# A change to a kernel

A Trainium2 kernel in raw Bass. Each change is traced through the code before it is run; then its result is given, and at the end why.

## The inputs

From the reference program:

~~~python
D_MODEL = 1024
BATCH = 1
SEQ = 256
DEPTH = 4
CHUNK = 64
N_MIXERS = 3
HEAD_DIM = 64
N_HEADS = D_MODEL // HEAD_DIM
FOX_BLOCK = 128
B_LEFT_CHUNKS = 8
REL_CLIP = 128
C_KV_HEADS = N_HEADS // 8
C_GROUP = N_HEADS // C_KV_HEADS
C_WINDOW = 128
C_LEFT_CHUNKS = C_WINDOW // CHUNK - 1
ROPE_THETA = 10000.0
D_FF = 2816
CONV_WIDTH = 3
PLE_DIM = 256
EPS = 1e-6
FORGET_BIAS = 4.0
N_A = (DEPTH + 2) // 3
N_B = (DEPTH + 1) // 3
N_C = DEPTH // 3
kernel_name = "hybrid_streaming_fox_relpos_swa_convffn"
_drawn_inputs = setup_inputs
def setup_inputs(seed: int = 0) -> dict:
    key = jax.random.key(seed)
    ks = jax.random.split(key, 24)
    f32 = jnp.float32
    D = D_MODEL
    nrm = lambda k, shape, s: jax.random.normal(k, shape, f32) * s
    gain = lambda k, shape: 1.0 + 0.05 * jax.random.normal(k, shape, f32)
    c_cols = D + 2 * C_KV_HEADS * HEAD_DIM
    return {
        "x": nrm(ks[0], (BATCH, SEQ, D), 1.0),
        "p": nrm(ks[1], (DEPTH, BATCH, SEQ, PLE_DIM), 1.0),
        "attn_norm": gain(ks[2], (DEPTH, D)),
        "w_in_a": nrm(ks[3], (N_A, D, 3 * D + N_HEADS), D ** -0.5),
        "b_f": FORGET_BIAS + 0.5 * jax.random.normal(ks[4], (N_A, N_HEADS), f32),
        "qn_a": gain(ks[5], (N_A, HEAD_DIM)),
        "kn_a": gain(ks[6], (N_A, HEAD_DIM)),
        "w_in_b": nrm(ks[7], (N_B, D, 3 * D), D ** -0.5),
        "rel_bias": nrm(ks[8], (N_B, 2 * REL_CLIP + 1, N_HEADS), 0.5),
        "qn_b": gain(ks[9], (N_B, HEAD_DIM)),
        "kn_b": gain(ks[10], (N_B, HEAD_DIM)),
        "w_in_c": nrm(ks[11], (N_C, D, c_cols), D ** -0.5),
        "sinks": nrm(ks[12], (N_C, N_HEADS), 0.5),
        "qn_c": gain(ks[13], (N_C, HEAD_DIM)),
        "kn_c": gain(ks[14], (N_C, HEAD_DIM)),
        "w_o": nrm(ks[15], (DEPTH, D, D), D ** -0.5),
        "ffn_norm": gain(ks[16], (DEPTH, D)),
        "w_up": nrm(ks[17], (DEPTH, D, 2 * D_FF), D ** -0.5),
        "conv_w": nrm(ks[18], (DEPTH, CONV_WIDTH, 2 * D_FF), CONV_WIDTH ** -0.5),
        "conv_b": nrm(ks[19], (DEPTH, 2 * D_FF), 0.01),
        "w_down": nrm(ks[20], (DEPTH, D_FF, D), D_FF ** -0.5),
        "ple_norm": gain(ks[21], (DEPTH, D)),
        "w_ple_gate": nrm(ks[22], (DEPTH, D, D), D ** -0.5),
        "w_ple_proj": nrm(ks[23], (DEPTH, PLE_DIM, D), PLE_DIM ** -0.5),
    }
def setup_inputs(seed=0):
    import zlib
    import numpy as np
    out = dict(_drawn_inputs(seed))
    spreads = {}
    factors = {'qn_a': 3.612,
     'kn_a': 4.14,
     'qn_b': 8.0,
     'kn_b': 8.0,
     'sinks': 8.0,
     'qn_c': 8.0,
     'kn_c': 8.0,
     'conv_b': 4.768,
     'ple_norm': 3.917}
    for name, (base, spread) in spreads.items():
        noise = np.random.default_rng([zlib.crc32(name.encode()), seed]).standard_normal(out[name].shape)
        drawn = base * np.exp(spread * noise) if base else spread * noise
        out[name] = __import__('jax').numpy.asarray(drawn.astype(out[name].dtype))
    for name, factor in factors.items():
        out[name] = (out[name] * factor).astype(out[name].dtype)
    return out
~~~

## The kernel

This version passes the check below. Parts that the changes do not touch are left out, as marked.

~~~python
from contextlib import ExitStack
import concourse.bass as bass
from concourse import mybir
import numpy as np
F32 = mybir.dt.float32
F32R = mybir.dt.float32r
ALU = mybir.AluOpType
ACT = mybir.ActivationFunctionType
AX = mybir.AxisListType
P = 128
D = 1024
SEQ = 256
DEPTH = 4
TT = SEQ // P
KC = D // P
HEADS = 16
HD = 64
D_FF = 2816
FC = D_FF // P
PLE = 256
EPS = 1e-6
CHUNK = 64
BIG = 1.0e30
FOX, REL, SWA = 0, 1, 2
MIXER = [i % 3 for i in range(DEPTH)]
UNIT = 2048
HALF = UNIT // 2
RING = 4
RAW = 4
IN_UNITS = {FOX: 12, REL: 12, SWA: 5}
ROW_UNITS = 4
DOWN_UNITS = FC // 2
DOWN_TAIL = 3
FIRST_IN, FIRST_O, FIRST_PLE, FIRST_UP, FIRST_DOWN, FIRST_GATE = [], [], [], [], [], []
# ... lines 35 to 43 left out
UNITS = _u
BLOCKS = {
# ... lines 46 to 49 left out
SEQUENCE = {m: [(0, 0), (1, 0), (0, 1), (1, 1)] + [(i, t) for i in range(2, len(b)) for t in range(TT)]
            for m, b in BLOCKS.items()}
FIRST_BLOCK = [sum(len(BLOCKS[m]) for m in MIXER[:i]) for i in range(DEPTH)]
ITEMS = {m: [s for s in SEQUENCE[m] if b[s[0]][0] != "v"] for m, b in BLOCKS.items()}
VS = {m: [s for s in SEQUENCE[m] if "v" in b[s[0]][0]] for m, b in BLOCKS.items()}
FIRST_ITEM = [sum(len(ITEMS[m]) for m in MIXER[:i]) for i in range(DEPTH)]
FIRST_V = [sum(len(VS[m]) for m in MIXER[:i]) for i in range(DEPTH)]
C_MASKF, C_MASKW, C_MASKB, C_SEL, C_COS, C_SIN, C_END = np.cumsum([0, SEQ, SEQ, 64, HEADS, 64, 128]).tolist()
S_GAIN, S_SINK, S_END = np.cumsum([0, DEPTH * 2 * HD, HEADS]).tolist()
CUM_LO = 32
PAIRS = HEADS // 2
LAG = {FOX: 1, REL: 1, SWA: 2}
EARLY_PIECES = {FOX: 8, REL: 8, SWA: 3}
STEP_PIECES = {FOX: {0: (8, 9), 1: (10, 11), 2: (12,), 3: (13,), 4: (14,), 5: (15,)}, SWA: {0: (3,)}}
STEP_PIECES[REL] = STEP_PIECES[FOX]
ITEMS_AFTER_PIECE = {FOX: {1: (2,), 3: (3,), 6: (4,), 7: (5,)}, SWA: {0: (2,), 1: (3,)}}
ITEMS_AFTER_PIECE[REL] = ITEMS_AFTER_PIECE[FOX]
STEP_ITEMS = {FOX: {1: (6, 7)}, REL: {1: (6, 7)}, SWA: {2: (4,), 3: (5,)}}
RSTD_ORDER = {FOX: range(8), REL: range(8), SWA: (0, 2, 1, 3, 4, 5)}
STEP_O = {FOX: {6: ((0, 0),), 7: ((1, 0),), 8: ((0, 1), (1, 1))},
          SWA: {6: ((0, 0),), 8: ((1, 0), (0, 1)), 9: ((1, 1),), 10: ((2, 0),)}}
STEP_O[REL] = STEP_O[FOX]
O_TAIL = {FOX: ((2, 0), (2, 1), (3, 0), (3, 1)), SWA: ((2, 1), (3, 0), (3, 1))}
O_TAIL[REL] = O_TAIL[FOX]
BEFORE_STEP_V = {FOX: {2: (1,)}, REL: {2: (1,)}, SWA: {}}
STEP_V = {FOX: {1: (0,), 4: (2,), 5: (3,)}, SWA: {}}
STEP_V[REL] = STEP_V[FOX]
STEP_SPLITS = {FOX: {1: (16,), 2: (17, 18), 3: (19,), 4: (20,), 5: (21,), 6: (22,), 7: (23,)},
               SWA: {1: (8,), 2: (9,)}}
STEP_SPLITS[REL] = STEP_SPLITS[FOX]
LAST_UNIT = [u for L in range(DEPTH) for u in (FIRST_PLE[L] - 1, FIRST_GATE[L] - 1, FIRST_GATE[L] + ROW_UNITS - 1)]
def last_block(m):
    return len(BLOCKS[m]) - 1
def item_heads(m, block):
    return 2 if BLOCKS[m][block][0] == "kv" else 8
def pieces(m):
    return [(i, g, t) for i in range(2, len(BLOCKS[m])) for g in range(BLOCKS[m][i][2]) for t in range(TT)]
class Chain:
    def __init__(self, engine, sem):
        self.engine, self.sem, self.n = engine, sem, 0
    def inc(self, ins):
        ins.then_inc(self.sem, 1)
        self.n += 1
    def wait(self):
        self.engine.wait_ge(self.sem, self.n)
def over_units(engine, first, count, body, peel=False):
    turns = count // RING
    def call(j, i):
        u = first + j
        half = lambda q: ((2 * u + q) % RAW, (2 * u + q) // RAW + 1 + (0 if i is None else i * (2 * RING // RAW)))
        body(u if i is None else i * RING + u, u % RING, half, j if i is None else i * RING + j)
    for j in range(RING if peel else 0):
        call(j, None)
    with engine.Fori(int(peel), turns) as i:
        for j in range(RING):
            call(j, i)
    for j in range(turns * RING, count):
        call(j, None)
def half_of(u):
    return lambda q: ((2 * u + q) % RAW, (2 * u + q) // RAW + 1)
def trunk(nc, weights, x_in, p_in, gains, smalls, gainT_in, bf_in, conv, wf_in, rel_in, ident_in, consts_in, out):
    with ExitStack() as ctx:
        sb = lambda name, shape, dt=F32, c=ctx: c.enter_context(nc.sbuf_tensor(name, shape, dt))
        sem = lambda name: ctx.enter_context(nc.semaphore(name))
# ... lines 114 to 126 left out
        ctx.enter_context(nc.sbuf_tensor("pad", [P, 8], F32))
# ... lines 128 to 145 left out
            gT_hi = sb("gT_hi", [P, FC, SEQ], F32R, ffn)
            gT_lo = sb("gT_lo", [P, FC, SEQ], F32R, ffn)
            gate_c = sb("gate_c", [P, 2, SEQ], F32, ffn)
            up_c = sb("up_c", [P, 2, SEQ], F32, ffn)
# ... lines 150 to 175 left out
        SC = {FOX: 4, REL: 4, SWA: 6}
# ... lines 177 to 179 left out
        def sc(m, h):
            slot = h % SC[m]
            return sc_tok[:, slot, :] if slot < 4 else sc_gain[:, slot - 4, :]
        psum = ctx.enter_context(nc.psum_tensor("bank", [P, 8, 512], F32))
# ... lines 184 to 193 left out
        def in_bank(i, t):
            return acc[2 * t + i] if i < 2 else acc[2 + t] if i == 3 else acc[t]
        def item_bank(m, i):
            if m == SWA and i >= 4:
                return acc[i - 4]
            return aux[i - 2] if 2 <= i < 4 else aux[2 + i % 2]
        def rstd_count(L, i):
            return FIRST_ITEM[L] + RSTD_ORDER[MIXER[L]].index(i) + 1
        def value_bank(pair):
            return aux[2 + pair % 2]
        def pt_bank(h):
            return acc[2 + h % 2]
        def up_banks(L, slot):
            b = 4 + 2 * ((slot - FIRST_UP[L]) % 2)
            return psum[:, b:b + 2, :]
        o_banks = [acc[0], acc[1], aux[0], aux[1]]
        ple_banks = [aux[2], aux[3], acc[2], acc[3]]
        def row_bank(n, t, b):
            return (o_banks if n % 3 == 1 else acc)[2 * t + b]
# ... lines 213 to 281 left out
        silu_done = sem("silu_done")
        prod_done = sem("prod_done")
        gT_hi_ready = sem("gT_hi_ready")
        gT_ready = sem("gT_ready")
# ... lines 286 to 293 left out
        def wait_tile(engine, update, t, b):
            if b == 0:
                engine.wait_ge(half_done, 2 * update + t + 1)
            elif t == 0:
                engine.wait_ge(tile_done, update + 1)
            else:
                engine.wait_ge(unit_used, LAST_UNIT[update] + 1)
        def wait_block(engine, L, i, t):
            if t == 0:
                engine.wait_ge(in_done, FIRST_BLOCK[L] + i + 1)
            else:
                engine.wait_ge(unit_used, FIRST_IN[L] + sum(b[2] for b in BLOCKS[MIXER[L]][:i + 1]))
        def group(L, name):
            return {"o": range(FIRST_O[L], FIRST_O[L] + ROW_UNITS),
                    "down": range(FIRST_GATE[L] - DOWN_TAIL, FIRST_GATE[L]),
                    "gate": range(FIRST_GATE[L], FIRST_GATE[L] + ROW_UNITS)}[name]
        def item_cols(m, n):
            return item_heads(m, ITEMS[m][n][0]) * HD
        def item_place(m, n):
            kind, c, _ = BLOCKS[m][ITEMS[m][n][0]]
            return ((qT_hi, qT_lo) if kind == "q" else (kT_hi, kT_lo)) + (4 * c, 2 if kind == "kv" else 4)
        def item_gain(L, i):
            which = 0 if BLOCKS[MIXER[L]][ITEMS[MIXER[L]][i][0]][0] == "q" else 1
            return gainT[:, L, which:which + 1]
# ... lines 318 to 343 left out
        def _(act):
            own = Chain(act, act_own)
            def split_hi(u, slot, half, first=False, halves=(0, 1)):
                for q in halves:
                    raw, loads = half(q)
                    act.wait_ge(raw_landed[raw], loads * 16)
                    if not first and q == halves[0]:
                        act.wait_ge(unit_used, u - (RING - 1))
                    nc.scalar.activation(w_hi[:, slot, q * HALF:(q + 1) * HALF], w_raw[:, raw, :], ACT.Copy).then_inc(hi_ready, 1)
            def split_next(u):
                if u + RING < UNITS:
                    split_hi(u + RING, u % RING, half_of(u + RING))
            def split_half(first, j):
                u = first + j // 2 + RING
                split_hi(u, u % RING, half_of(u), halves=(j % 2,))
            def later(half):
                return lambda q: (half(q)[0], half(q)[1] + 2 * RING // RAW)
            def split_looped(u, slot, half, k):
                split_hi(u + RING, slot, later(half))
            def square(n, t):
                for b in range(2):
                    c = slice(b * 512, (b + 1) * 512)
                    if n:
                        act.wait_ge(x_ready, 4 * (n - 1) + 2 * t + b + 1)
                    elif b == 0:
                        act.wait_ge(x_landed[t], 16)
                    ins = nc.scalar.activation(tok[:, t, c], x[:, t, c], ACT.Square, scale=D ** -0.5,
                                               accum_out=ssq[:, t, b:b + 1])
                ins.then_inc(ssq_ready, 1)
            def round_hT(n, t):
                for b in range(2):
                    act.wait_ge(tr_done, 4 * n + 2 * t + b + 1)
                    nc.scalar.activation(hT_hi[:, 4 * b:4 * b + 4, t * P:(t + 1) * P],
                                         row_bank(n, t, b)[:, :].rearrange("p (c s) -> p c s", c=4),
                                         ACT.Copy).then_inc(hT_hi_ready, 1)
            def sigmoids(L, t):
                for b in range(2):
                    wait_tile(act, 3 * L + 2, t, b)
                    nc.scalar.activation(tok[:, t, b * 512:(b + 1) * 512], acc[2 * t + b][:, :],
                                         ACT.Sigmoid).then_inc(sg_ready, 1)
            def norm(n, units, before=None, between=None):
                units = list(units)
                if before:
                    before(0)
                    split_half(units[0], 0)
                    square(n, 0)
                    split_half(units[0], 1)
                    split_next(units[1])
                else:
                    square(n, 0)
                    for u in units[:-2]:
                        split_next(u)
                round_hT(n, 0)
                if before:
                    before(1)
                if units[:-2]:
                    split_next(units[-2])
                square(n, 1)
                if between:
                    split_next(units[-1])
                    between()
                    round_hT(n, 1)
                else:
                    split_next(units[-1])
                    round_hT(n, 1)
# ... lines 409 to 416 left out
            act.wait_ge(small_landed, 80)
            nc.scalar.activation(wf_hi[:], wf_raw[:], ACT.Copy).then_inc(wf_hi_ready, 1)
            nc.scalar.activation(nsink[:], sink, ACT.Copy, scale=-1.0).then_inc(sink_ready, 1)
            act.wait_ge(consts_landed, 16)
            nc.scalar.activation(sel[:], sel_raw, ACT.Copy).then_inc(sel_ready, 1)
            for L in range(DEPTH):
                m = MIXER[L]
                item0, v0 = FIRST_ITEM[L], FIRST_V[L]
                act.wait_ge(p_landed, 16 * (L + 1))
                nc.scalar.activation(p_hi[:], p_raw[:], ACT.Copy).then_inc(ps_hi, 1)
                def copy_items(*items):
                    for i in items:
                        n = item0 + i
                        act.wait_ge(qk_tr, n + 1)
                        hi, _, c, k = item_place(m, i)
                        t = ITEMS[m][i][1]
                        nc.scalar.activation(hi[:, c:c + k, t * P:(t + 1) * P],
                                             item_bank(m, i)[:, 0:k * P].rearrange("p (c s) -> p c s", c=k),
                                             ACT.Copy, scale=1.0 if m == SWA else item_gain(L, i)).then_inc(qkT_hi_ready, 1)
                def evacuate_item(i):
                    blk, t = ITEMS[m][i]
# ... lines 438 to 440 left out
                    if n >= 3:
                        act.wait_ge(qk_tr, n - 2)
                    nc.scalar.activation(qn[:, n % 3, 0:cols], src[:, 0:cols], ACT.Copy).then_inc(raw_ready, 1)
                    if n:
                        act.wait_ge(hsum_ready, n)
# ... lines 446 to 452 left out
                def evacuate_v(j):
                    blk, t = VS[m][j]
                    c = BLOCKS[m][blk][1]
                    wait_block(act, L, blk, t)
                    nc.scalar.activation(v_hi[:, t, c * 512:(c + 1) * 512], in_bank(blk, t)[:, :], ACT.Copy).then_inc(v_hi_ready, 1)
                def gate_logs():
                    act.wait_ge(f_z, L // 3 + 1)
                    own.inc(nc.scalar.activation(fe[:], fz[:], ACT.Abs))
                    own.wait()
                    own.inc(nc.scalar.activation(fe[:], fe[:], ACT.Exp, scale=-1.0))
                    own.wait()
                    nc.scalar.activation(fe[:], fe[:], ACT.Ln, bias=1.0).then_inc(f_ln, 1)
                def round_cum():
                    act.wait_ge(cum_sum, L // 3 + 1)
                    act.wait_ge(cum_zero, 1)
                    nc.scalar.activation(cum[HD:HD + HEADS, :], fz[:], ACT.Copy)
                    nc.scalar.activation(cum[0:HEADS, :], fz[:], ACT.Copy).then_inc(cum_hi_ready, 1)
                if L == 0:
                    act.wait_ge(gainT_ready, 3)
# ... lines 472 to 506 left out
                def exps(h):
                    g = HEADS * L + h
                    for qb in range(2):
                        c0, c1 = (0, P) if qb == 0 else (P, 3 * P)
                        if m == SWA:
                            act.wait_ge(max_ready, h // 2 + 1)
                        else:
                            act.wait_ge(s_min, 2 * g + qb + 1)
                        nc.scalar.activation(sc(m, h)[:, c0:c1], sc(m, h)[:, c0:c1], ACT.Exp,
                                             bias=nmax[:, qb, h:h + 1], scale=qr[:, qb, h:h + 1] if m == SWA else -1.0,
                                             accum_out=den[:, qb, h:h + 1]).then_inc(p_ready, 1)
                def sink_exps(pair):
                    act.wait_ge(esum_ready, pair + 1)
                    hs = slice(2 * pair, 2 * pair + 2)
                    nc.scalar.activation(esink[:, :, hs], esink[:, :, hs], ACT.Exp).then_inc(esink_ready, 1)
                def round_pT(h):
                    g = HEADS * L + h
                    pair = h // 2
                    act.wait_ge(pt_done, g + 1)
                    if PAIRS * L + pair >= 2:
                        act.wait_ge(pv_done, PAIRS * L + pair - 1)
                    nc.scalar.activation(pT_hi[:, pair % 2, h % 2, :], pt_bank(h)[:, 0:3 * P], ACT.Copy).then_inc(pt_hi_ready, 1)
                def round_o(pair):
                    act.wait_ge(pv_done, PAIRS * L + pair + 1)
                    if m != SWA:
                        act.wait_ge(unit_used, FIRST_IN[L] + (11 if pair < 4 else 12))
                    else:
                        act.wait_ge(unit_used, FIRST_IN[L] + 5)
                    for e in range(2):
                        r = slice(e * HD, (e + 1) * HD)
                        ins = nc.scalar.activation(hT_hi[r, pair, :], value_bank(pair)[r, e * SEQ:(e + 1) * SEQ], ACT.Copy)
                    ins.then_inc(o_hi_ready, 1)
# ... lines 539 to 555 left out
                        evacuate_item(5)
                    for j in STEP_V[m].get(s, ()):
                        evacuate_v(j)
                    if m != SWA and LAG[m] <= s < PAIRS + LAG[m]:
                        round_pT(2 * (s - LAG[m]))
                        round_pT(2 * (s - LAG[m]) + 1)
                    copy_items(*STEP_ITEMS[m].get(s, ()))
                    for j in STEP_SPLITS[m].get(s, ()):
                        split_half(first, j)
                    if s == PAIRS + 1:
                        split_next(FIRST_O[L])
                n1 = 3 * L + 1
                split_next(FIRST_O[L] + 1)
                split_next(FIRST_O[L] + 2)
                square(n1, 0)
                square(n1, 1)
                act.wait_ge(ple_first, L + 1)
                for b in range(2):
                    nc.scalar.activation(pp[:, 0, b * 512:(b + 1) * 512], ple_banks[b][:, :], ACT.Copy).then_inc(pp_first, 1)
                round_hT(n1, 0)
                split_half(FIRST_O[L] + 3, 0)
                round_hT(n1, 1)
                split_half(FIRST_O[L] + 3, 1)
                split_next(FIRST_PLE[L])
                def up_unit(u, slot, half, k):
                    b = slot % 2
                    act.wait_ge(unit_used, u + 1)
                    if not isinstance(k, int) or FC * L + k >= 1:
                        act.wait_ge(up_sum, k + FC * L)
                    nc.scalar.activation(cross_c[:], up_banks(L, slot)[:, :, SEQ:2 * SEQ], ACT.Copy).then_inc(cross_out, 1)
                    split_hi(u + RING, slot, later(half), halves=(0,))
                    act.wait_ge(up_sum, k + (FC * L + 1))
                    c = conv_sb[:, L, k, :]
                    if not isinstance(k, int) or FC * L + k >= 2:
                        act.wait_ge(gT_ready, k + (FC * L - 1))
                    nc.scalar.activation(gate_c[:, b, :], both_c[:, 0, :], ACT.Identity,
                                         bias=c[:, 3:4], scale=c[:, 2:3]).then_inc(conv_first, 1)
                    nc.scalar.activation(up_c[:, b, :], both_c[:, 1, :], ACT.Identity,
                                         bias=c[:, 7:8], scale=c[:, 6:7]).then_inc(conv_first, 1)
                    split_hi(u + RING, slot, later(half), halves=(1,))
                    act.wait_ge(conv_done, k + (FC * L + 1))
                    nc.scalar.activation(gate_c[:, b, :], gate_c[:, b, :], ACT.Silu).then_inc(silu_done, 1)
                    act.wait_ge(prod_done, k + (FC * L + 1))
                    nc.scalar.activation(gT_hi[:, k, :], gate_c[:, b, :], ACT.Copy).then_inc(gT_hi_ready, 1)
                act.preload_act_table(ACT.Silu)
                over_units(act, FIRST_UP[L], FC, up_unit, peel=L == 0)
                over_units(act, FIRST_DOWN[L], DOWN_UNITS - DOWN_TAIL, split_looped)
                norm(3 * L + 2, group(L, "down"))
                act.preload_act_table(ACT.Sigmoid)
                if L + 1 < DEPTH:
                    norm(3 * L + 3, group(L, "gate"), before=lambda t: sigmoids(L, t))
                else:
                    sigmoids(L, 0)
                    sigmoids(L, 1)
        @block.vector
        def _(dve):
            own = Chain(dve, dve_own)
            def split_lo(u, slot, half, halves=(0, 1)):
                for q in halves:
                    dve.wait_ge(hi_ready, u * 2 + (q + 1))
                    cols = slice(q * HALF, (q + 1) * HALF)
                    nc.vector.tensor_tensor(w_lo[:, slot, cols], w_raw[:, half(q)[0], :], w_hi[:, slot, cols].bitcast(F32),
                                            ALU.subtract).then_inc(lo_ready, 1)
            def split_next(u):
                if u + RING < UNITS:
                    split_lo(u + RING, u % RING, half_of(u + RING))
            def split_half(first, j):
                u = first + j // 2 + RING
                split_lo(u, u % RING, half_of(u), halves=(j % 2,))
            def split_looped(u, slot, half, k):
                split_lo(u + RING, slot, half)
            def add_tile(n, t):
                for b in range(2):
                    c = slice(b * 512, (b + 1) * 512)
                    wait_tile(dve, n - 1, t, b)
                    nc.vector.tensor_tensor(x[:, t, c], x[:, t, c], row_bank(n, t, b)[:, :], ALU.add).then_inc(x_ready, 1)
            def add_gated(L, t):
                for b in range(2):
                    c = slice(b * 512, (b + 1) * 512)
                    dve.wait_ge(sg_ready, 4 * L + 2 * t + b + 1)
                    if t == 0 and b == 0:
                        dve.wait_ge(pp_first, 2 * (L + 1))
                        dve.wait_ge(pp_second, 2 * (L + 1))
                    own.inc(nc.vector.tensor_tensor(tok[:, t, c], tok[:, t, c], pp[:, t, c], ALU.mult))
                    own.wait()
                    nc.vector.tensor_tensor(x[:, t, c], x[:, t, c], tok[:, t, c], ALU.add).then_inc(x_ready, 1)
            def normalise(n, t):
                dve.wait_ge(rstd_ready, 2 * n + t + 1)
                if n == 0:
                    dve.wait_ge(gain0_landed, 16)
                else:
                    dve.wait_ge(gain_landed, 16 * n)
                for b in range(2):
                    c = slice(b * 512, (b + 1) * 512)
                    nc.vector.scalar_tensor_tensor(tok[:, t, c], x[:, t, c], rstd[:, t:t + 1], gain[:, c],
                                                   ALU.mult, ALU.mult).then_inc(tok_ready, 1)
            def rest_hT(n, t):
                for b in range(2):
                    dve.wait_ge(hT_hi_ready, 4 * n + 2 * t + b + 1)
                    part = (slice(None), slice(4 * b, 4 * b + 4), slice(t * P, (t + 1) * P))
                    nc.vector.tensor_tensor(hT_lo[part], row_bank(n, t, b)[:, :].rearrange("p (c s) -> p c s", c=4),
                                            hT_hi[part].bitcast(F32), ALU.subtract).then_inc(hT_ready, 1)
            def norm(n, units, add, between=None):
                units = list(units)
                add(0)
                if n % 3 == 0:
                    split_half(units[0], 0)
                    normalise(n, 0)
                    split_half(units[0], 1)
                    split_half(units[1], 0)
                    rest_hT(n, 0)
                    split_half(units[1], 1)
                    add(1)
                    split_next(units[-2])
                else:
                    normalise(n, 0)
                    for u in units[:-2]:
                        split_next(u)
                    rest_hT(n, 0)
                    split_next(units[-2])
                    add(1)
                if between:
                    split_next(units[-1])
                    normalise(n, 1)
                    between()
                    rest_hT(n, 1)
                else:
                    normalise(n, 1)
                    split_next(units[-1])
                    rest_hT(n, 1)
# ... lines 686 to 695 left out
            dve.wait_ge(wf_hi_ready, 1)
            nc.vector.tensor_tensor(wf_lo[:], wf_raw[:], wf_hi[:].bitcast(F32), ALU.subtract).then_inc(wf_ready, 1)
            for L in range(DEPTH):
                m = MIXER[L]
                item0, v0 = FIRST_ITEM[L], FIRST_V[L]
                dve.wait_ge(ps_hi, L + 1)
                nc.vector.tensor_tensor(p_lo[:], p_raw[:], p_hi[:].bitcast(F32), ALU.subtract).then_inc(ps_ready, 1)
                def sum_item(i):
                    n, cols = item0 + i, item_cols(m, i)
                    dve.wait_ge(sq_ready, n + 1)
                    if i >= 4:
                        dve.wait_ge(hrstd_ready, rstd_count(L, i - 4))
                    elif item0:
                        dve.wait_ge(hrstd_ready, item0)
                    nc.vector.reduce_sum(hsum[:, n % 4, 0:cols // HD],
                                         sq[:, 0:cols].rearrange("p (h d) -> p h d", d=HD),
                                         axis=AX.X).then_inc(hsum_ready, 1)
                def turn_item(i):
# ... lines 714 to 718 left out
                    if which:
                        item = qn[:, n % 3, 0:cols].rearrange("p (h d) -> p h d", d=HD)
                        dve.wait_ge(hrstd_ready, rstd_count(L, i))
                        nc.vector.tensor_tensor(item, item, hrstd[:, n % 2, 0:heads].unsqueeze(2).to_broadcast([P, heads, HD]),
                                                ALU.mult).then_inc(qn_scaled, 1)
                        dve.wait_ge(qn_scaled, i // 2 + 1)
                    if i >= 2:
# ... lines 726 to 761 left out
                def gate_in():
                    k = L // 3
                    dve.wait_ge(f_done, k + 1)
                    nc.vector.tensor_scalar(fz[:], aux[1][0:HEADS, 0:SEQ], bf[:, k:k + 1], None, ALU.add).then_inc(f_z, 1)
                def gate_sum():
                    k = L // 3
                    own.inc(nc.vector.tensor_scalar(fmin[:], fz[:], 0.0, None, ALU.min))
                    own.wait()
                    dve.wait_ge(f_ln, k + 1)
                    nc.vector.tensor_tensor_scan(fz[:], fmin[:], fe[:], 0.0, ALU.add, ALU.subtract).then_inc(cum_sum, 1)
                def rest_cum():
                    dve.wait_ge(cum_hi_ready, L // 3 + 1)
                    for r in (HD + CUM_LO, CUM_LO):
                        ins = nc.vector.tensor_tensor(cum[r:r + HEADS, :], fz[:], cum[0:HEADS, :].bitcast(F32), ALU.subtract)
                    ins.then_inc(cum_ready, 1)
# ... lines 777 to 838 left out
                def sink_sums(pair):
                    hs = slice(2 * pair, 2 * pair + 2)
                    dve.wait_ge(s_min, 2 * (HEADS * L + 2 * pair + 2))
                    dve.wait_ge(hrstd_ready, item0 + (4 if pair < 4 else 6))
                    own.inc(nc.vector.tensor_tensor(nmax[:, :, hs], nmax[:, :, hs], qr[:, :, hs], ALU.mult))
                    own.wait()
                    nc.vector.scalar_tensor_tensor(nmax[:, :, hs], nmax[:, :, hs], -1.0,
                                                   nsink[:, hs].unsqueeze(1).to_broadcast([P, 2, 2]),
                                                   ALU.mult, ALU.min).then_inc(max_ready, 1)
                    dve.wait_ge(max_ready, pair + 1)
                    nc.vector.tensor_tensor(esink[:, :, hs], nmax[:, :, hs], sink[:, hs].unsqueeze(1).to_broadcast([P, 2, 2]),
                                            ALU.add).then_inc(esum_ready, 1)
                def invert_sums(h):
                    dve.wait_ge(p_ready, 2 * (HEADS * L + h + 1))
                    if m == SWA:
                        dve.wait_ge(esink_ready, h // 2 + 1)
                        own.inc(nc.vector.tensor_tensor(den[:, :, h:h + 1], den[:, :, h:h + 1], esink[:, :, h:h + 1], ALU.add))
                        own.wait()
                    nc.vector.reciprocal(den[:, :, h:h + 1], den[:, :, h:h + 1]).then_inc(rden_ready, 1)
                def rest_pT(h):
                    pair = h // 2
                    dve.wait_ge(pt_hi_ready, HEADS * L + h + 1)
                    nc.vector.tensor_tensor(pT_lo[:, pair % 2, h % 2, :], pt_bank(h)[:, 0:3 * P],
                                            pT_hi[:, pair % 2, h % 2, :].bitcast(F32), ALU.subtract).then_inc(pt_ready, 1)
                def rest_o(pair):
                    dve.wait_ge(o_hi_ready, PAIRS * L + pair + 1)
                    for e in range(2):
                        r = slice(e * HD, (e + 1) * HD)
                        ins = nc.vector.tensor_tensor(hT_lo[r, pair, :], value_bank(pair)[r, e * SEQ:(e + 1) * SEQ],
                                                      hT_hi[r, pair, :].bitcast(F32), ALU.subtract)
                    ins.then_inc(o_ready, 1)
# ... lines 870 to 900 left out
                            rest_pT(2 * (s - LAG[m]))
                            rest_pT(2 * (s - LAG[m]) + 1)
                    rest_items(*STEP_ITEMS[m].get(s, ()))
                    if m == SWA and s < 2:
                        sum_item(4 + s)
                        turn_item(4 + s)
                    if s == PAIRS + 1:
                        split_next(FIRST_O[L])
                n1 = 3 * L + 1
                split_next(FIRST_O[L] + 1)
                split_half(FIRST_O[L] + 2, 0)
                add_tile(n1, 0)
                split_half(FIRST_O[L] + 2, 1)
                add_tile(n1, 1)
                normalise(n1, 0)
                normalise(n1, 1)
                rest_hT(n1, 0)
                split_half(FIRST_O[L] + 3, 0)
                rest_hT(n1, 1)
                split_half(FIRST_O[L] + 3, 1)
                dve.wait_ge(unit_used, FIRST_PLE[L] + 1)
                for b in range(2):
                    nc.vector.tensor_copy(pp[:, 1, b * 512:(b + 1) * 512], ple_banks[2 + b][:, :]).then_inc(pp_second, 1)
                split_next(FIRST_PLE[L])
                def up_unit(u, slot, half, k):
                    b = slot % 2
                    c = conv_sb[:, L, k, :]
                    dve.wait_ge(cross_out, k + (FC * L + 1))
                    nc.vector.tensor_tensor(both_c[:], up_banks(L, slot)[:, :, 0:SEQ], cross_c[:], ALU.add).then_inc(up_sum, 1)
                    split_lo(u + RING, slot, half, halves=(0,))
                    dve.wait_ge(conv_first, k * 2 + (2 * FC * L + 2))
                    for tap in (1, 0):
                        lag = 2 - tap
                        for side, buf in ((0, gate_c), (1, up_c)):
                            if tap == 0:
                                dve.wait_ge(conv_tap, k * 2 + (2 * FC * L + side + 1))
                            ins = nc.vector.scalar_tensor_tensor(
                                buf[:, b, lag:SEQ], both_c[:, side, 0:SEQ - lag],
                                c[:, 4 * side + tap:4 * side + tap + 1], buf[:, b, lag:SEQ], ALU.mult, ALU.add)
                            if tap == 1:
                                ins.then_inc(conv_tap, 1)
                    ins.then_inc(conv_done, 1)
                    split_lo(u + RING, slot, half, halves=(1,))
                over_units(dve, FIRST_UP[L], FC, up_unit)
                over_units(dve, FIRST_DOWN[L], DOWN_UNITS - DOWN_TAIL, split_looped)
                norm(3 * L + 2, group(L, "down"), lambda t: add_tile(3 * L + 2, t))
                if L + 1 < DEPTH:
                    norm(3 * L + 3, group(L, "gate"), lambda t: add_gated(L, t))
                else:
                    add_gated(L, 0)
                    add_gated(L, 1)
        @block.gpsimd
        def _(pool):
            own = Chain(pool, pool_own)
            def load_gain(n):
                pool.wait_ge(tok_ready, 4 * n)
                pool.dma_start(gain[:], bass.AP(gains.tensor, n * D, [[0, P], [1, D]])).then_inc(gain_landed, 16)
            def load_bias(pair):
                pool.dma_start(rel[:, pair % 2, :, :], rel_in[:, 2 * pair:2 * pair + 2, :]).then_inc(rel_landed[pair % 2], 16)
            def rsqrt(dst, src, width, done):
                own.inc(nc.gpsimd.tensor_scalar(src, src, EPS, None, ALU.add))
                own.wait()
                nc.gpsimd.tensor_tensor(dst, src, neghalf[:, 0:width], ALU.pow).then_inc(done, 1)
            def norm_rstd(n):
                for t in range(TT):
                    pool.wait_ge(ssq_ready, 2 * n + t + 1)
                    own.inc(nc.gpsimd.tensor_tensor(ssq[:, t, 0:1], ssq[:, t, 0:1], ssq[:, t, 1:2], ALU.add))
                    own.wait()
                    rsqrt(rstd[:, t:t + 1], ssq[:, t, 0:1], 1, rstd_ready)
            own.inc(nc.gpsimd.memset(neghalf[:], -0.5))
            own.wait()
            pool.dma_start(small[:], bass.AP(smalls.tensor, 0, [[0, P], [1, S_END]])).then_inc(small_landed, 16)
# ... lines 973 to 978 left out
            pool.dma_start(conv_sb[:], conv).then_inc(small_landed, 16)
            nc.gpsimd.memset(cum[:].bitcast(F32), 0.0).then_inc(cum_zero, 1)
            pool.wait_ge(small_landed, 80)
            for L in range(DEPTH):
                if MIXER[L] != SWA:
                    nc.gpsimd.tensor_scalar(gainT[:, L, 0:1], gainT[:, L, 0:1], HD ** -0.5 if MIXER[L] == REL else -(HD ** -0.5),
                                            None, ALU.mult).then_inc(gainT_ready, 1)
            own.inc(nc.gpsimd.tensor_scalar(hgain[:, :, 0, :], hgain[:, :, 0, :], HD ** -0.5, None, ALU.mult))
            own.wait()
            for L in range(DEPTH):
# ... lines 989 to 1009 left out
                def item_rstd(i):
                    n, heads = item0 + i, item_heads(m, ITEMS[m][i][0])
                    blk, t = ITEMS[m][i]
                    kind, c, _ = BLOCKS[m][blk]
                    pool.wait_ge(hsum_ready, n + 1)
                    into = qr[:, t, 8 * c:8 * c + 8] if m == SWA and kind == "q" else hrstd[:, n % 2, 0:heads]
                    rsqrt(into, hsum[:, n % 4, 0:heads], heads, hrstd_ready)
                def scale_item(i):
                    n, heads = item0 + i, item_heads(m, ITEMS[m][i][0])
                    item = qn[:, n % 3, 0:heads * HD].rearrange("p (h d) -> p h d", d=HD)
                    pool.wait_ge(raw_ready, n + 1)
                    pool.wait_ge(hrstd_ready, n + 1)
                    nc.gpsimd.tensor_tensor(item, item, hrstd[:, n % 2, 0:heads].unsqueeze(2).to_broadcast([P, heads, HD]),
                                            ALU.mult).then_inc(qn_ready, 1)
                def turn_item(i):
                    n, heads = item0 + i, item_heads(m, ITEMS[m][i][0])
# ... lines 1026 to 1041 left out
                def prepare_bias(pair):
                    pool.wait_ge(rel_landed[pair % 2], 16 * (pair // 2 + 1))
                    r = rel[:, pair % 2, :, SEQ - CHUNK:SEQ]
                    nc.gpsimd.tensor_tensor(r, r, maskB.unsqueeze(1).to_broadcast([P, 2, CHUNK]), ALU.add).then_inc(bias_ready, 1)
                def normalise_p(h):
                    pool.wait_ge(rden_ready, HEADS * L + h + 1)
                    for c, qb in ((slice(0, P), 0), (slice(P, 3 * P), 1)):
                        nc.gpsimd.tensor_scalar(sc(m, h)[:, c], sc(m, h)[:, c], den[:, qb, h:h + 1], 1.0,
                                                ALU.mult, ALU.mult).then_inc(pn_ready, 1)
                if m == SWA:
                    item_rstd(0)
# ... lines 1053 to 1059 left out
                else:
                    for i in range(len(ITEMS[m])):
                        if i == 6 and m == REL:
                            prepare_bias(0)
                            prepare_bias(1)
                        item_rstd(i)
                        scale_item(i)
                for s in range(PAIRS):
                    if m == REL and s + 2 < PAIRS:
                        pool.wait_ge(s_min, 2 * (HEADS * L + 2 * s + 2))
                        load_bias(s + 2)
                    if m == REL and s and s + 1 < PAIRS:
                        prepare_bias(s + 1)
                    normalise_p(2 * s)
                    normalise_p(2 * s + 1)
                    if m == SWA and s < 2:
                        turn_item(4 + s)
                    if m == SWA and 1 <= s < 3:
                        item_rstd(3 + s)
                if m == SWA:
                    pool.wait_ge(pt_done, HEADS * L + 12)
                    load_gain(3 * L + 1)
                norm_rstd(3 * L + 1)
                load_gain(3 * L + 2)
                def up_unit(u, slot, half, k):
                    b = slot % 2
                    pool.wait_ge(silu_done, k + (FC * L + 1))
                    nc.gpsimd.tensor_tensor(gate_c[:, b, :], gate_c[:, b, :], up_c[:, b, :], ALU.mult).then_inc(prod_done, 1)
                    pool.wait_ge(gT_hi_ready, k + (FC * L + 1))
                    nc.gpsimd.tensor_tensor(gT_lo[:, k, :], gate_c[:, b, :], gT_hi[:, k, :].bitcast(F32), ALU.subtract).then_inc(gT_ready, 1)
                over_units(pool, FIRST_UP[L], FC, up_unit)
                norm_rstd(3 * L + 2)
                if L + 1 < DEPTH:
                    load_gain(3 * L + 3)
        @block.tensor
        def _(pe):
            def three(out_ap, l_hi, l_lo, r_hi, r_lo, start, stop):
                nc.tensor.matmul(out_ap, l_hi, r_hi, start=start, stop=False, skip_group_check=True)
                nc.tensor.matmul(out_ap, l_hi, r_lo, start=False, stop=False, skip_group_check=True)
                return nc.tensor.matmul(out_ap, l_lo, r_hi, start=False, stop=stop, skip_group_check=True)
            def transpose_tok(n, t):
                for b in range(2):
                    pe.wait_ge(tok_ready, 4 * n + 2 * t + b + 1)
                    for c in range(4):
                        k = 4 * b + c
                        last = nc.tensor.transpose(row_bank(n, t, b)[:, c * P:(c + 1) * P],
                                                   tok[:, t, k * P:(k + 1) * P], ident[:])
                    last.then_inc(tr_done, 1)
            def rows_unit(first, k, count, t, left_hi, left_lo, banks, chunks=(0, 1)):
                slot = (first + k) % RING
                ts = slice(t * P, (t + 1) * P)
                for j in chunks:
                    c = 2 * k + j
                    for l, ws in ((left_hi, (w_hi, w_lo)), (left_lo, (w_hi,))):
                        for w in ws:
                            for b in range(2):
                                col = j * D + b * 512
                                last = nc.tensor.matmul(
                                    banks[2 * t + b][:, :], l[:, c, ts], w[:, slot, col:col + 512],
                                    start=(c == 0 and l is left_hi and w is w_hi),
                                    stop=(c == 2 * count - 1 and l is left_lo), skip_group_check=True)
                return last
            def last_rows_unit(first, k, count, t, left_hi, left_lo, banks):
                slot = (first + k) % RING
                ts = slice(t * P, (t + 1) * P)
# ... lines 1125 to 1134 left out
            def wait_unit(u):
                pe.wait_ge(lo_ready, u * 2 + 2)
            def second_pass(first, ks, count, left_hi, left_lo, next_norm):
                for k in ks:
                    if k == ks[-1] and next_norm is not None:
                        transpose_tok(next_norm, 0)
                    rows = last_rows_unit if k == ks[-1] else rows_unit
                    rows(first, k, count, 1, left_hi, left_lo, acc).then_inc(unit_used, 1)
            pe.wait_ge(ident_landed, 16)
            transpose_tok(0, 0)
            for L in range(DEPTH):
# ... lines 1146 to 1148 left out
                def in_unit(i, g, u, t):
                    kind, _, units = BLOCKS[m][i]
                    width = 256 if kind == "kv" else 512
                    chunks = KC // units
                    ts = slice(t * P, (t + 1) * P)
                    for c in range(chunks):
                        k = chunks * g + c
                        col = slice(c * width, (c + 1) * width)
                        last = three(in_bank(i, t)[:, 0:width], hT_hi[:, k, ts], hT_lo[:, k, ts],
                                     w_hi[:, u % RING, col], w_lo[:, u % RING, col], k == 0, k == KC - 1)
                    return last
# ... lines 1160 to 1254 left out
                def transpose_p(h):
                    g = HEADS * L + h
                    pe.wait_ge(pn_ready, 2 * g + 2)
                    if h == 0:
                        pe.wait_ge(sq_ready, item0 + (4 if m == SWA else 8))
                        pe.wait_ge(v_ready, FIRST_V[L] + (2 if m == SWA else 0))
                    if h >= 2:
                        pe.wait_ge(pt_ready, g - 1)
                    for c in range(3):
                        last = nc.tensor.transpose(pt_bank(h)[:, c * P:(c + 1) * P], sc(m, h)[:, c * P:(c + 1) * P], ident[:])
                    last.then_inc(pt_done, 1)
                def values(pair):
                    pe.wait_ge(pt_ready, HEADS * L + 2 * pair + 2)
                    if pair in (0, 4):
                        pe.wait_ge(v_ready, FIRST_V[L] + (2 if m == SWA or pair == 0 else 4))
                    if pair < 2 and m != SWA:
                        pe.wait_ge(qkT_ready, item0 + len(ITEMS[m]) - 1 + pair)
# ... lines 1272 to 1323 left out
                pe.wait_ge(pp_first, 2 * (L + 1))
                def up_unit(u, slot, half, k):
                    wait_unit(u)
                    if not isinstance(k, int) or FC * L + k >= 2:
                        pe.wait_ge(up_sum, k + (FC * L - 1))
                    for side in range(2):
                        for c in range(KC):
                            if side == 0 and c in (0, KC // 2):
                                pe.wait_ge(hT_ready, 4 * (n0 + 1) + (3 if c == 0 else 4))
                            col = slice(c * 256 + side * P, c * 256 + (side + 1) * P)
                            into = up_banks(L, slot)[:, side, :]
                            nc.tensor.matmul(into, w_hi[:, slot, col], hT[:, c, :, :], start=c == 0, stop=c == KC - 1,
                                             skip_group_check=True)
                            last = nc.tensor.matmul(into[:, 0:SEQ], w_lo[:, slot, col], hT_hi[:, c, :], start=False,
                                                    stop=c == KC - 1, skip_group_check=True)
                    last.then_inc(unit_used, 1)
# ... lines 1340 to 1343 left out
                for k in range(head):
                    wait_unit(FIRST_DOWN[L] + k)
                    pe.wait_ge(gT_ready, FC * L + 2 * k + 2)
                    for t in range(TT):
                        last = rows_unit(FIRST_DOWN[L], k, DOWN_UNITS, t, gT_hi, gT_lo, acc)
                    last.then_inc(unit_used, 1)
                for k in tail:
                    wait_unit(FIRST_DOWN[L] + k)
                    pe.wait_ge(gT_ready, FC * L + 2 * k + 2)
                    rows = last_rows_unit if k == tail[-1] else rows_unit
                    last = rows(FIRST_DOWN[L], k, DOWN_UNITS, 0, gT_hi, gT_lo, acc)
# ... lines 1355 to 1366 left out
def in_units(w, order=None):
    w = w.reshape(KC, P, w.shape[1])
    out = []
    if w.shape[2] % 512:
        out.append(w[:, :, -256:].transpose(1, 0, 2).reshape(P, UNIT))
    for c in order or range(0, w.shape[2] - 511, 512):
        for g in range(2):
            out.append(w[4 * g:4 * g + 4, :, c:c + 512].transpose(1, 0, 2).reshape(P, UNIT))
    return out
def row_units(w):
    w = w.reshape(w.shape[0] // (2 * P), 2, P, D)
    return [a.transpose(1, 0, 2).reshape(P, UNIT) for a in w]
def up_units(w):
    w = w.reshape(KC, P, 2, FC, P)
    return [w[:, :, :, j].transpose(1, 0, 2, 3).reshape(P, UNIT) for j in range(FC)]
# ... lines 1382 to 1390 left out
    half = HD // 2
# ... lines 1392 to 1398 left out
def kernel(**inputs):
# ... lines 1400 to 1403 left out
    for L, m in enumerate(MIXER):
# ... lines 1405 to 1413 left out
    arrays = {
# ... lines 1415 to 1419 left out
        "gainT_in": np.tile(np.stack(heads).transpose(2, 0, 1), (2, 1, 1)),
# ... lines 1421 to 1429 left out
    args = {k: nc.dram_tensor(k, val.shape, F32, kind="ExternalInput").ap() for k, val in arrays.items()}
    out = nc.dram_tensor("out", (SEQ, D), F32, kind="ExternalOutput").ap()
# ... lines 1432 to 1435 left out
~~~

## The check

Each version is built for the chip and then run in the instruction-level simulator with its race detector on. The run must end, and the outputs must be finite and agree with the reference within bounds. A version can fail by a data race, a semaphore race, a deadlock, NaN or inf, wrong values, a read of memory that it has not written, or a refusal by the build. The simulator fills memory that was never written with NaN and refuses most reads of bytes that still belong to an earlier tile.

## Change 1, to the kernel above

~~~diff
--- before.py
+++ after.py
@@ -922,12 +922,23 @@
                 for b in range(2):
                     nc.vector.tensor_copy(pp[:, 1, b * 512:(b + 1) * 512], ple_banks[2 + b][:, :]).then_inc(pp_second, 1)
                 split_next(FIRST_PLE[L])
+                def product(b, count):
+                    dve.wait_ge(silu_done, count)
+                    nc.vector.tensor_tensor(gate_c[:, b, :], gate_c[:, b, :], up_c[:, b, :], ALU.mult).then_inc(prod_done, 1)
+                def rest_g(b, count, k):
+                    dve.wait_ge(gT_hi_ready, count)
+                    nc.vector.tensor_tensor(gT_lo[:, k, :], gate_c[:, b, :], gT_hi[:, k, :].bitcast(F32),
+                                            ALU.subtract).then_inc(gT_ready, 1)
                 def up_unit(u, slot, half, k):
                     b = slot % 2
                     c = conv_sb[:, L, k, :]
                     dve.wait_ge(cross_out, k + (FC * L + 1))
                     nc.vector.tensor_tensor(both_c[:], up_banks(L, slot)[:, :, 0:SEQ], cross_c[:], ALU.add).then_inc(up_sum, 1)
+                    if not isinstance(k, int) or k:
+                        product(1 - b, k + FC * L)
                     split_lo(u + RING, slot, half, halves=(0,))
+                    if not isinstance(k, int) or k:
+                        rest_g(1 - b, k + FC * L, k + -1)
                     dve.wait_ge(conv_first, k * 2 + (2 * FC * L + 2))
                     for tap in (1, 0):
                         lag = 2 - tap
@@ -941,7 +952,10 @@
                                 ins.then_inc(conv_tap, 1)
                     ins.then_inc(conv_done, 1)
                     split_lo(u + RING, slot, half, halves=(1,))
-                over_units(dve, FIRST_UP[L], FC, up_unit)
+                over_units(dve, FIRST_UP[L], FC, up_unit, peel=True)
+                last = (FIRST_UP[L] + FC - 1) % RING % 2
+                product(last, FC * (L + 1))
+                rest_g(last, FC * (L + 1), FC - 1)
                 over_units(dve, FIRST_DOWN[L], DOWN_UNITS - DOWN_TAIL, split_looped)
                 norm(3 * L + 2, group(L, "down"), lambda t: add_tile(3 * L + 2, t))
                 if L + 1 < DEPTH:
@@ -1081,13 +1095,6 @@
                     load_gain(3 * L + 1)
                 norm_rstd(3 * L + 1)
                 load_gain(3 * L + 2)
-                def up_unit(u, slot, half, k):
-                    b = slot % 2
-                    pool.wait_ge(silu_done, k + (FC * L + 1))
-                    nc.gpsimd.tensor_tensor(gate_c[:, b, :], gate_c[:, b, :], up_c[:, b, :], ALU.mult).then_inc(prod_done, 1)
-                    pool.wait_ge(gT_hi_ready, k + (FC * L + 1))
-                    nc.gpsimd.tensor_tensor(gT_lo[:, k, :], gate_c[:, b, :], gT_hi[:, k, :].bitcast(F32), ALU.subtract).then_inc(gT_ready, 1)
-                over_units(pool, FIRST_UP[L], FC, up_unit)
                 norm_rstd(3 * L + 2)
                 if L + 1 < DEPTH:
                     load_gain(3 * L + 3)
~~~

### Trace

1. The diff, hunk by hunk.
- Hunk 1a adds the DVE helpers `product` (waits `silu_done`, writes `gate_c[:, b, :]`, increments `prod_done`) and `rest_g` (waits `gT_hi_ready`, writes `gT_lo[:, k, :]`, increments `gT_ready`).
- Hunk 1b calls them inside the DVE `up_unit` for the previous unit: buffer `1 - b`, count `k + FC * L`, index `k + -1`. `product` comes after the `up_sum` add, and `rest_g` after the first `split_lo`.
- Hunk 2 sets `peel=True` for the DVE loop and adds a final `product(last, ...)` and `rest_g(last, ..., FC - 1)`.
- Hunk 3 removes the Pool `up_unit` and its `over_units`, which held the only other increments of `prod_done` and `gT_ready`.
- The ACT and PE programs are unchanged.

2. Loop shape. `FC = 22` and `RING = 4`, so `turns = 5`. With `peel=True`, calls with `i=None` run j = 0..3 and k = 0..3. Then `Fori(1, 5)` covers k = 4..19, and the tail j = 20, 21 has integer k. Each k runs once, 22 in all. The guard `if not isinstance(k, int) or k` skips only k = 0, which has no predecessor inside the layer. In the loop k is at least 4, so `k + -1` is at least 3. The indices stay in 0..21, and the peel is what makes the guard work.

3. Buffer parity. `b = slot % 2`, and the slot advances by one modulo 4 per unit, so the previous unit sits in `1 - b`. The final one is `(FIRST_UP[L] + 21) % 4 % 2`, which is the parity of unit k = 21. These agree with ACT, which uses the same `slot % 2`.

4. Counts. The old Pool code waited `silu_done >= k + FC*L + 1` for unit k. The new code at unit k handles unit k-1 and waits `silu_done >= k + FC*L`, which is the same value for that unit. `gT_hi_ready` matches in the same way. The final calls wait `FC * (L + 1)`, 22 for L = 0. Total increments per layer are 21 + 1 = 22 for both `prod_done` and `gT_ready`. By number alone everything balances.

5. Operands. `product` reads two SBUF F32 tensors and writes SBUF. `rest_g` reads `gate_c` and `gT_hi` bitcast to F32 and writes the F32R `gT_lo`, the form of the existing `split_lo`. All cover full partitions, so both inputs start in quadrant 0, and the Trainium skill's VectorE page gives its hang condition only for inputs starting in different quadrants. PSUM is not touched. The operands are legal by what is printed.

6. Is the delay by one unit compatible with what ACT expects? ACT for unit k, in program order:
- `act.wait_ge(unit_used, u + 1)`, and from the second unit on `act.wait_ge(up_sum, k + FC * L)`;
- the copy into `cross_c`, `.then_inc(cross_out, 1)`;
- `split_hi` half 0, `act.wait_ge(up_sum, k + (FC * L + 1))`, the `gT_ready` wait, two `Identity` activations with `conv_first`;
- `split_hi` half 1, `act.wait_ge(conv_done, k + (FC * L + 1))`, Silu with `silu_done`;
- `act.wait_ge(prod_done, k + (FC * L + 1))`, the copy to `gT_hi` with `gT_hi_ready`.

ACT therefore still ends unit k by waiting for the product of the same unit k.

7. First trip by hand, L = 0, k = 0.
- PE finishes its matmuls, so `unit_used` allows ACT to start. The up_sum wait is skipped, since `FC * L + k >= 1` is false. ACT makes `cross_out` = 1.
- DVE passes `wait_ge(cross_out, 1)`, adds, and makes `up_sum` = 1. With k = 0 it skips `product`, does `split_lo` half 0 and skips `rest_g`.
- ACT passes up_sum >= 1 and makes `conv_first` = 2. Its second split gives the `hi_ready` that DVE's second `split_lo` needs.
- DVE passes conv_first >= 2, runs the four taps, makes `conv_done` = 1, and does `split_lo` half 1.
- ACT passes conv_done >= 1, makes `silu_done` = 1 and stands at `act.wait_ge(prod_done, 1)`.
- `prod_done` is 0.

8. Second trip, L = 0, k = 1, on DVE. Its first line is `dve.wait_ge(cross_out, k + (FC * L + 1))`, i.e. cross_out >= 2. The only increment of `cross_out` is ACT's `cross_c` copy, and the second one belongs to ACT's unit 1. ACT reaches it only after passing `act.wait_ge(prod_done, 1)` of unit 0. The first increment of `prod_done` is `product(1 - b, 1)` in DVE's unit 1, which stands after the cross_out wait and the add. So ACT waits for DVE's `product`, and DVE waits for ACT's next cross copy.

9. Can another engine break this ring? Pool no longer runs any `up_unit`. After `load_gain(2)` it goes to `norm_rstd(2)`, which waits for `ssq_ready` from ACT squares that come after ACT's up loop. PE can finish unit 1, then at k = 2 waits `up_sum >= 1`, which is met. At k = 3 it needs `up_sum >= 2`, which DVE never reaches. Neither one touches `prod_done` or `cross_out`. Could a later ACT instruction pass the blocked wait? The Trainium skill's TensorE page gives ScalarE and VectorE strict FIFO queues, so the later cross copy cannot overtake it. `split_hi` offers no exit either, as it too is on ACT.

10. Could something fail earlier than the stall? No new instruction executes before it: `product` and `rest_g` are skipped at k = 0, and DVE halts at k = 1. Peeling only unrolls work already done. The lost Pool reads of `gate_c`, `up_c` and `gT_hi` are accesses removed, so they add no unordered pair before the stall. The `k + -1` index on a loop value has the same kind as `k + (FC * L + 1)` and the printed `u + RING` arithmetic. How the builder lowers it is not shown, leaving a small residue.

11. Other places. Middle trip k = 10, were it reached: DVE would need `cross_out >= 11` while ACT sits at `prod_done >= 10` of unit 9, whose increment is in DVE's unit 10. The ring has the same form. At the end, the post-loop `product` would follow DVE's unit 21 and ACT's unit 21 would be waiting for it with no dependence the other way, so only the interior crossings close. The left-out parts listed for the kernel do not stand between these lines.

12. Weighing. The counts, parity, indices and operands all hold. The schedule does not: ACT's unit 0 wait on `prod_done` and DVE's unit 1 wait on `cross_out` depend on each other on every schedule, in layer 0. The forecast is that the run will stop in the first FFN up-projection with ACT and DVE waiting for ever, ahead of any race or value fault.

Verdict before the run: it deadlocks (chance of passing: 2 in 100).

### Result

The version deadlocked.

~~~text
DeadlockException: Deadlock detected!
simulate(): machine quiescent with 24 timeline(s) still parked — deadlock:
  core 0 I-13053: parked on SemWait { wait: SyncWait { sync_type: semaphore, id: 105, ant_name: Some("lo_ready"), wait_mode: sem_ge_reg, wait_value: None, wait_reg: Some("SP_tmp_67") }, receive_overhead_ns: 0 }
  core 0 I-3391: parked on SemWait { wait: SyncWait { sync_type: semaphore, id: 170, ant_name: Some("cross_out"), wait_mode: sem_ge_imm, wait_value: Some(2), wait_reg: None }, receive_overhead_ns: 7 }
  core 0 I-493: parked on SemWait { wait: SyncWait { sync_type: semaphore, id: 176, ant_name: Some("prod_done"), wait_mode: sem_ge_imm, wait_value: Some(1), wait_reg: None }, receive_overhead_ns: 8 }
[cut]
~~~

## Trying a fix

Steps 7 and 8 found it: I-493 is ACT's `prod_done` >= 1 and I-3391 is DVE's `cross_out` >= 2; I-13053 is a `lo_ready` wait using an SP register, and the rest is cut. ACT's rounding must lag one unit too, keeping DVE's pipelining.

~~~diff
--- before.py
+++ after.py
@@ -578,4 +578,7 @@
                 split_half(FIRST_O[L] + 3, 1)
                 split_next(FIRST_PLE[L])
+                def round_g(b, count, k):
+                    act.wait_ge(prod_done, count)
+                    nc.scalar.activation(gT_hi[:, k, :], gate_c[:, b, :], ACT.Copy).then_inc(gT_hi_ready, 1)
                 def up_unit(u, slot, half, k):
                     b = slot % 2
@@ -585,4 +588,6 @@
                     nc.scalar.activation(cross_c[:], up_banks(L, slot)[:, :, SEQ:2 * SEQ], ACT.Copy).then_inc(cross_out, 1)
                     split_hi(u + RING, slot, later(half), halves=(0,))
+                    if not isinstance(k, int) or k:
+                        round_g(1 - b, k + FC * L, k + -1)
                     act.wait_ge(up_sum, k + (FC * L + 1))
                     c = conv_sb[:, L, k, :]
@@ -596,8 +601,7 @@
                     act.wait_ge(conv_done, k + (FC * L + 1))
                     nc.scalar.activation(gate_c[:, b, :], gate_c[:, b, :], ACT.Silu).then_inc(silu_done, 1)
-                    act.wait_ge(prod_done, k + (FC * L + 1))
-                    nc.scalar.activation(gT_hi[:, k, :], gate_c[:, b, :], ACT.Copy).then_inc(gT_hi_ready, 1)
                 act.preload_act_table(ACT.Silu)
-                over_units(act, FIRST_UP[L], FC, up_unit, peel=L == 0)
+                over_units(act, FIRST_UP[L], FC, up_unit, peel=True)
+                round_g((FIRST_UP[L] + FC - 1) % RING % 2, FC * (L + 1), FC - 1)
                 over_units(act, FIRST_DOWN[L], DOWN_UNITS - DOWN_TAIL, split_looped)
                 norm(3 * L + 2, group(L, "down"))
~~~

ACT now makes the next cross copy before waiting for the previous product, so DVE reaches `product`; the rounding then releases `rest_g` before `conv_first` is needed. Each layer still gives 21 + 1 `gT_hi_ready` increments. Buffer reuse keeps its `gT_ready` wait, which covers unit k - 2. Remaining risks are the lowering of `k + -1`, the extra peel in later layers and unseen memory overlaps in left-out lines. These look small. Chance of passing: 88 in 100.

The patched version passed the check.

The run confirms that the lagging `round_g` ends the deadlock, and that the counts and the reuse of the two buffers hold in the simulator; the patched version was not run on a chip. The patch cures the fault and leaves every DVE line of the change in place. It gives up the rounding into `gT_hi` within the same unit and the rolled first turn in later layers. No other printed place needs mending.

## Why change 1 failed

The rule comes from the code: two in-order programs must not each wait for an increment that the other issues later. The Trainium skill's TensorE page gives ScalarE and VectorE strict FIFO queues, so a chip would hang too (not run). In the kernel before the change Pool, a third engine, made the product's increment for a unit without waiting for the next unit's `cross_out`.

The trace in hindsight. Step 8 decided it, with step 7 supplying the first half, and both hold. Recounted: 21 + 1 = 22 increments per layer, PE at k = 3 needs `up_sum` 2, and at k = 10 the waits would be 11 and 10. Step 10 left a doubt about how `k + -1` is lowered: the failing version built and ran up to the stall, and the patched version, which uses the same form on ACT as well, passed. The operand legality in step 5 is likewise borne out in the simulator.

To carry over. When work is moved to another engine and delayed by one loop trip, check whether any engine still waits for its result in the same trip, and whether the moved work now sits behind a wait that this engine feeds only in its next trip. Balanced counts do not show this.
